# A change to a kernel

A Trainium2 kernel in raw Bass for eight cores. Each change is traced through the code before it is run; then its result is given, and at the end why.

## The inputs

From the reference program:

~~~python
D_MODEL = 2048
BATCH = 8
SEQ = 2048
DEPTH = 1
HEAD_DIM = 128
N_HEADS_SB = 8
N_HEADS_FOX = 8
D_SB = N_HEADS_SB * HEAD_DIM
D_FOX = N_HEADS_FOX * HEAD_DIM
D_FF = -(-8 * D_MODEL // (3 * 256)) * 256
Q_BLOCK = 128
RMS_EPS = 1e-6
SPLIT_SIZES = (D_SB, D_SB, D_SB, D_FOX, D_FOX, D_FOX, N_HEADS_FOX, D_MODEL, D_MODEL)
SPLIT_POINTS = (D_SB, 2 * D_SB, 3 * D_SB,
                3 * D_SB + D_FOX, 3 * D_SB + 2 * D_FOX, 3 * D_SB + 3 * D_FOX,
                3 * D_SB + 3 * D_FOX + N_HEADS_FOX,
                3 * D_SB + 3 * D_FOX + N_HEADS_FOX + D_MODEL)
D_IN = 3 * D_SB + 3 * D_FOX + N_HEADS_FOX + 2 * D_MODEL
kernel_name = "hybrid_stickbreak_forgetting_gated_block"
def setup_inputs(seed: int = 0) -> dict:
    key = jax.random.key(seed)
    ks = jax.random.split(key, 14)
    f32 = jnp.float32
    def dense(k, fan_in, fan_out):
        return jax.random.normal(k, (DEPTH, fan_in, fan_out), f32) * (fan_in ** -0.5)
    def gain(k):
        return 1.0 + 0.02 * jax.random.normal(k, (DEPTH, D_MODEL), f32)
    return {
        "x": jax.random.normal(ks[0], (BATCH, SEQ, D_MODEL), f32),
        "norm_mix_pre": gain(ks[1]),
        "norm_mix_post": gain(ks[2]),
        "w_in": dense(ks[3], D_MODEL, D_IN),
        "b_forget": 3.0 + 0.1 * jax.random.normal(ks[4], (DEPTH, N_HEADS_FOX), f32),
        "w_branch_sb": dense(ks[5], D_SB, D_MODEL),
        "w_branch_fox": dense(ks[6], D_FOX, D_MODEL),
        "w_out": dense(ks[7], D_MODEL, D_MODEL),
        "norm_ffn_pre": gain(ks[8]),
        "norm_ffn_post": gain(ks[9]),
        "w_ffn_gate": dense(ks[10], D_MODEL, D_FF),
        "w_ffn_up": dense(ks[11], D_MODEL, D_FF),
        "w_ffn_down": dense(ks[12], D_FF, D_MODEL),
    }
~~~

## The kernel

This version passes the check below. Parts that the changes do not touch are left out, as marked.

~~~python
import numpy as np
import ml_dtypes
from contextlib import ExitStack
import concourse.bass as bass
import concourse.mybir as mybir
from concourse.bass_utils import run_bass_kernel_spmd
F32 = mybir.dt.float32
BF16 = mybir.dt.bfloat16
AF = mybir.ActivationFunctionType
ALU = mybir.AluOpType
D = 2048
S = 2048
NH = 8
DH = 128
DFF = 5632
DIN = 10248
KC = D // 128
FC = DFF // 128
NB = S // 128
NCH = S // 512
EPS = 1e-6
SCALE = DH ** -0.5
COL_F = 6144
COL_GSB = 6152
COL_GFX = 8200
EPOCH = 30000
class Res:
    __slots__ = ("name", "w", "rs")
    def __init__(self, name):
        self.name = name
        self.w = None
        self.rs = {}
class DSem:
    __slots__ = ("sem", "count")
    def __init__(self, sem):
        self.sem = sem
        self.count = 0
class Eng:
    def __init__(self, kb, name):
        self.kb = kb
        self.name = name
        self.sem = kb.new_sem("e_" + name)
        self.own_sems = {self.sem}
        self.count = 0
        self.waited = {}
        self.prog = []
    def wait(self, ev):
        sem, val = ev
        if self.waited.get(sem, 0) >= val:
            return
        self.prog.append(("w", sem, val))
        self.waited[sem] = val
    def tick(self):
        if self.count >= EPOCH:
            self.sem = self.kb.new_sem("e_" + self.name)
            self.own_sems.add(self.sem)
            self.count = 0
        self.count += 1
        return (self.sem, self.count)
    def replay(self, eng):
        for it in self.prog:
            if it[0] == "w":
                eng.wait_ge(it[1], it[2])
            else:
                _, calls, sem, inc = it
# ... lines 66 to 72 left out
class KB:
    def __init__(self, nc, stack):
        self.nc = nc
        self.stack = stack
        self.nsem = 0
        self.pe = Eng(self, "pe")
        self.act = Eng(self, "act")
        self.dve = Eng(self, "dve")
        self.pool = Eng(self, "pool")
        self.sp = Eng(self, "sp")
    def new_sem(self, name):
        self.nsem += 1
        return self.stack.enter_context(self.nc.semaphore(f"{name}_{self.nsem}"))
    def dsem(self, name):
        return DSem(self.new_sem("d_" + name))
    @staticmethod
    def _deps(reads, writes):
        evs = []
        for r in reads:
            if r.w is not None:
                evs.append(r.w)
        for r in writes:
            if r.w is not None:
                evs.append(r.w)
            for s, v in r.rs.items():
                evs.append((s, v))
        return evs
    @staticmethod
    def _commit(ev, reads, writes):
        s, v = ev
        for r in reads:
            if r.rs.get(s, 0) < v:
                r.rs[s] = v
        for r in writes:
            r.w = ev
            r.rs = {}
    def op(self, E, meth, kw, reads=(), writes=()):
        return self.group(E, [(meth, kw)], reads, writes)
    def group(self, E, calls, reads=(), writes=()):
        for ev in self._deps(reads, writes):
            if E is self.pe and ev[0] in E.own_sems:
                continue
            E.wait(ev)
        ev = E.tick()
        E.prog.append(("o", list(calls), ev[0], 1))
        self._commit(ev, reads, writes)
        return ev
    def dma(self, Q, ds, out, in_, reads=(), writes=()):
        return self.dma_multi(Q, ds, [(out, in_)], reads, writes)
    def dma_multi(self, Q, ds, pairs, reads=(), writes=()):
        for ev in self._deps(reads, writes):
            Q.wait(ev)
        Q.prog.append(("o", [("dma_start", dict(out=o, in_=i)) for o, i in pairs], ds.sem, 16))
        ds.count += 16 * len(pairs)
        ev = (ds.sem, ds.count)
        self._commit(ev, reads, writes)
        return ev
class Alloc:
    BASE = 16512
    LIMIT = 16512 + 212736
    def __init__(self, nc):
        self.nc = nc
        self.top = self.BASE
        self.n = 0
        self.live = []
        self.dead = []
    def mark(self):
        return self.top
    def release(self, m):
        keep = []
        for it in self.live:
            (self.dead if it[0] >= m else keep).append(it)
        self.live = keep
        self.top = m
    def kill(self, res):
        keep = []
        for it in self.live:
            (self.dead if it[2] is res else keep).append(it)
        self.live = keep
    def register(self, off, end, res):
        for (o, e, r) in self.dead:
            if o < end and off < e:
                evs = list(r.rs.items())
                if r.w is not None:
                    evs.append(r.w)
                for s_, v in evs:
                    if res.rs.get(s_, 0) < v:
                        res.rs[s_] = v
        self.live.append((off, end, res))
    def alloc(self, name, shape, dtype):
        nbytes = int(np.prod(shape[1:])) * (2 if dtype == BF16 else 4)
        off = (self.top + 63) // 64 * 64
        assert off + nbytes <= self.LIMIT, f"SBUF overflow allocating {name}: {off + nbytes - self.LIMIT} over"
        self.top = off + nbytes
        self.last_off = off
        self.last_end = off + nbytes
        self.n += 1
        return self.nc.alloc_sbuf_tensor_at(f"{name}_{self.n}", shape, dtype, offset=off)
class Filler:
    def __init__(self, items, nticks):
        self.items = list(items)
        self.left = max(1, nticks)
        self.credit = 0.0
    def tick(self, w=1):
        if self.items:
            self.credit += len(self.items) * min(1.0, w / max(1, self.left))
        self.left -= w
        while self.credit >= 1.0 - 1e-9 and self.items:
            self.items.pop(0)()
            self.credit -= 1.0
    def burst(self, k):
        for _ in range(k):
            if self.items:
                self.items.pop(0)()
    def flush(self):
        while self.items:
            self.items.pop(0)()
class Slot:
    def __init__(self, kb, name, shape, dtype, dma=False):
        self.t = kb.al.alloc(name, shape, dtype)
        self.r = Res(name)
        kb.al.register(kb.al.last_off, kb.al.last_end, self.r)
        self.ds = kb.dsem(name) if dma else None
        self.kb = kb
        self.name = name
        self.off = kb.al.last_off
    def view(self, shape, dtype):
        kb = self.kb
        kb.al.n += 1
        return kb.nc.alloc_sbuf_tensor_at(f"{self.name}_v{kb.al.n}", shape, dtype, offset=self.off)
class WStream:
    def __init__(self, kb, stage, q):
        self.kb = kb
        self.stage = list(stage)
        self.q = q
        self.ahead = 1
        self.far = 1
        self.hold = False
        self.ce = kb.dve
        self.items = []
# ... lines 213 to 215 left out
        self.nu = 0
    def add(self, src, dst, own=False):
        self.items.append((src, dst, own))
    def queue(self, q):
        self.q = q
        for sl in self.stage:
            sl.ds = self.kb.dsem(sl.name)
    def load(self):
        sl = self.stage[self.turn % len(self.stage)]
        self.turn += 1
        src = self.items[len(self.at)][0]
        self.kb.dma(self.q, sl.ds, sl.t[:, :, :].rearrange("p a b -> p (a b)"),
                    src.rearrange("p a b -> p (a b)"), writes=[sl.r])
        self.at.append(sl)
    def pump(self):
        kb = self.kb
        while self.nc < len(self.items):
            src, dst, own = self.items[self.nc]
            if self.nc >= self.nu + (self.far if own else self.ahead):
                break
            if len(self.at) == self.nc:
                self.load()
            sl = self.at[self.nc]
            kb.op(self.ce, "tensor_copy", dict(out=dst.t[:, :, :].rearrange("p a b -> p (a b)"),
                                              in_=sl.t[:, :, :].rearrange("p a b -> p (a b)")),
                  reads=[sl.r], writes=[dst.r])
            self.nc += 1
        while not self.hold and len(self.at) < min(len(self.items), self.nc + len(self.stage)):
            self.load()
    def use(self):
        dst = self.items[self.nu][1]
        self.nu += 1
        self.pump()
        return dst
def build_nc(debug=None, upto=99):
    nc = bass.Bass("TRN2", target_bir_lowering=False)
    G = {}
    G["wqkv_t"] = nc.dram_tensor("wqkv_t", [48, 128, KC, 128], F32, kind="ExternalInput").ap()
    G["wf_t"] = nc.dram_tensor("wf_t", [128, KC, 8], F32, kind="ExternalInput").ap()
    G["wg_t"] = nc.dram_tensor("wg_t", [32, 128, KC, 128], F32, kind="ExternalInput").ap()
    G["wb_t"] = nc.dram_tensor("wb_t", [KC, 128, 2 * NH, 128], F32, kind="ExternalInput").ap()
    G["wo_t"] = nc.dram_tensor("wo_t", [16, 128, 4, 512], F32, kind="ExternalInput").ap()
    G["wfg_t"] = nc.dram_tensor("wfg_t", [FC, 128, KC, 128], F32, kind="ExternalInput").ap()
    G["wfu_t"] = nc.dram_tensor("wfu_t", [FC, 128, KC, 128], F32, kind="ExternalInput").ap()
    G["wfd_t"] = nc.dram_tensor("wfd_t", [44, 128, 4, 512], F32, kind="ExternalInput").ap()
    G["bf_d"] = nc.dram_tensor("bfg", [128, 128], F32, kind="ExternalInput").ap()
    G["cbf_d"] = nc.dram_tensor("cbf", [128, 3 * 128], BF16, kind="ExternalInput").ap()
    G["cf_d"] = nc.dram_tensor("cf32", [128, 4 * 128 + 1], F32, kind="ExternalInput").ap()
    G["x"] = nc.dram_tensor("x", [S, D], F32, kind="ExternalInput").ap()
    G["grow"] = nc.dram_tensor("grow", [4, 128, D], F32, kind="ExternalInput").ap()
    G["out"] = nc.dram_tensor("out", [S, D], F32, kind="ExternalOutput").ap()
    G["OTs"] = nc.dram_tensor("OTs", [2 * NH, DH, S], BF16).ap()
    G["Ls"] = nc.dram_tensor("Ls", [NH, NB, 128], F32).ap()
    G["mixs"] = nc.dram_tensor("mixs", [S, D], F32).ap()
    G["hs"] = nc.dram_tensor("hs", [S, D], F32).ap()
    G["u2s"] = nc.dram_tensor("u2s", [S, D], BF16).ap()
    G["ffs"] = nc.dram_tensor("ffs", [S, D], F32).ap()
    G["dbg"] = None
    if debug is not None:
        G["dbg"] = {k: nc.dram_tensor("dbg_" + k, shp, dt, kind="ExternalOutput").ap()
                    for k, (shp, dt) in debug.items()}
    with ExitStack() as top:
        arena = top.enter_context(nc.sbuf_tensor("arena", [128, 212736], mybir.dt.uint8))
        kb = KB(nc, top)
        kb.al = Alloc(nc)
        banks = []
        pairs = []
        for i in range(4):
            t = top.enter_context(nc.psum_tensor(f"ps{i}", [128, 1024], F32))
# ... lines 285 to 290 left out
            def _(e):
                kb.sp.replay(e)
            @block.tensor
            def _(e):
                kb.pe.replay(e)
            @block.scalar
            def _(e):
                kb.act.replay(e)
            @block.vector
            def _(e):
                kb.dve.replay(e)
            @block.gpsimd
            def _(e):
                kb.pool.replay(e)
    return nc
def _emit(nc, kb, banks, pairs, G, upto):
    PE, ACT, DVE, POOL, SP = kb.pe, kb.act, kb.dve, kb.pool, kb.sp
    al = kb.al
    wqkv_t, wf_t, wg_t, wb_t, wo_t = G["wqkv_t"], G["wf_t"], G["wg_t"], G["wb_t"], G["wo_t"]
# ... lines 310 to 317 left out
    kb.dma(SP, cbf.ds, cbf.t[:, :], cbf_d, writes=[cbf.r])
    def small_loads():
        kb.dma(SP, bfg.ds, bfg.t[:, :], bf_d, writes=[bfg.r])
        kb.dma(SP, wf32.ds, wf32.t[:, :, :], wf_t, writes=[wf32.r])
# ... lines 322 to 338 left out
    wbf = [Slot(kb, f"wbf{i}", [128, KC, 128], BF16) for i in range(4)]
# ... lines 340 to 344 left out
    uTr = [Res(f"uT_{i}") for i in range(NB)]
    uTr[0], uTr[8] = uTh[0].r, uTh[1].r
# ... lines 347 to 349 left out
    uTg = [Res(f"uTg_{i}") for i in range(NB)]
    for i in range(NB):
        kb.al.live.append((uTh[i // 8].off, uTh[i // 8].off + KC * S, uTg[i]))
    m_att = al.mark()
    def uTs(k, a, b):
        hf = a // 1024
        return uTh[hf].t[:, k, a - hf * 1024:b - hf * 1024]
    def dump(name, src_ap, src_res, dst_ap=None):
        if dbg is None or name not in dbg:
            return
        ds = kb.dsem("dbg" + name)
        ev = kb.dma(SP, ds, dbg[name] if dst_ap is None else dst_ap, src_ap, reads=[src_res])
        final_events.append(ev)
    def finish():
        for ev in final_events:
            SP.wait(ev)
    def mk_qkv(par):
        q_ = Slot(kb, f"qT{par}", [128, S], BF16)
        k_ = Slot(kb, f"kT{par}", [128, S], BF16)
        v_ = Slot(kb, f"V{par}", [128, NB, 128], BF16)
        return (q_, k_, v_)
    m_q = al.mark()
    al.top = al.LIMIT - 6 * S
    qkv = [mk_qkv(0)]
    al.top = m_q
    al.LIMIT -= 6 * S
    NXS = 5
# ... lines 377 to 386 left out
    def xload(i):
        kb.dma(SP, xs[i % NXS].ds, xs[i % NXS].t[:, :], xn[i * 128:(i + 1) * 128, :], writes=[xs[i % NXS].r])
    def front_block(i):
        x, u = xs[i % NXS], ut[i % 2]
        kb.op(ACT, "activation", dict(out=sqj.t[:, :], in_=x.t[:, :], func=AF.Square, accum_out=rs1.t[:, i:i + 1]),
              reads=[x.r], writes=[sqj.r, rs1r[i]])
        kb.op(ACT, "activation", dict(out=rs1.t[:, 16 + i:17 + i], in_=rs1.t[:, i:i + 1], func=AF.Ln, scale=1.0 / D,
                                      bias=eps_f), reads=[cf.r], writes=[rs1r[i]])
        kb.op(ACT, "activation", dict(out=rs1.t[:, 32 + i:33 + i], in_=rs1.t[:, 16 + i:17 + i], func=AF.Exp, scale=-0.5),
              writes=[rs1r[i]])
        kb.op(DVE, "scalar_tensor_tensor", dict(out=u.t[:, :], in0=x.t[:, :], scalar=rs1.t[:, 32 + i:33 + i],
                                                in1=g1.t[:, :], op0=ALU.mult, op1=ALU.mult),
              reads=[x.r, rs1r[i], g1.r], writes=[u.r])
        if i + NXS < NB:
            xload(i + NXS)
    def front_turn(i):
        u = ut[i % 2]
        hf, c0 = i // 8, (i % 8) * 128
        for g in range(2):
            bt, br_ = banks[(2, 3, 6, 7)[2 * (i % 2) + g]]
            btb = bt[:, :].bitcast(BF16)
            kb.group(PE, [("transpose", dict(out=btb[:, k * 128:(k + 1) * 128],
                                             in_=u.t[:, (8 * g + k) * 128:(8 * g + k + 1) * 128],
                                             identity=ident_bf)) for k in range(8)],
                     reads=[u.r, cbf.r], writes=[br_])
            src = btb[:, 0:1024].rearrange("p (a b) -> p a b", b=128)
            dst = uTh[hf].t[:, 8 * g:8 * g + 8, c0:c0 + 128]
            if g == 0:
                kb.op(ACT, "activation", dict(out=dst, in_=src, func=AF.Copy), writes=[br_, uTr[i]])
            else:
                kb.op(DVE, "tensor_copy", dict(out=dst, in_=src), writes=[br_, uTg[i]])
    bF, rF = banks[4]
    def f_block(blk):
        calls = [("matmul", dict(out=bF[:, blk:128:NB], lhsT=uTs(k, blk * 128, (blk + 1) * 128),
                                 rhs=wfb.t[:, k, :], start=(k == 0), stop=(k == KC - 1))) for k in range(KC)]
        kb.group(PE, calls, reads=[uTr[blk], uTg[blk], wfb.r], writes=[rF])
    evq = []
    clock = {"t": 0, "row": 0, "step": 0, "defer": False}
    def run_evq(bank=None, before=1 << 30):
        for it in list(evq):
            if it[2] < before and (bank is None or it[0] == bank):
                evq.remove(it)
                it[1]()
    def take_bank(i):
        run_evq(bank=i)
        return banks[i]
    def defer(bank, fn):
        if clock["defer"]:
            evq.append((bank, fn, clock["step"]))
        else:
            fn()
    def copy_out(bank, dst, src, sc, wr):
        if clock["defer"]:
            evq.append((bank, lambda: kb.op(ACT, "activation", dict(out=dst, in_=src, func=AF.Copy, scale=sc), writes=wr),
                        clock["step"]))
        else:
            kb.op(DVE, "tensor_scalar", dict(out=dst, in0=src, scalar1=sc, scalar2=None, op0=ALU.mult), writes=wr)
    def at(off, *a, **kw):
        sv = al.top
        al.top = off
        sl = Slot(kb, *a, **kw)
        assert sl.off == off
        al.top = sv
        return sl
# ... lines 451 to 466 left out
        def g1_():
            i_ = cnt["p"] % 2
            bt, br_ = take_bank(i_)
            cnt["p"] += 1
            kb.op(PE, "matmul", dict(out=bt[:, 0:128], lhsT=zf.t[:, :], rhs=tri_f, start=True, stop=True),
                  reads=[zf.r, cf.r], writes=[br_])
            copy_out(i_, za.t[:, :], bt[:, 0:128], 1.0, [br_, za.r])
            gt["i"] = i_
        def g2_():
            run_evq(bank=gt["i"])
            i_ = cnt["p"] % 2
            bt, br_ = take_bank(i_)
            cnt["p"] += 1
            kb.op(PE, "matmul", dict(out=bt[:, 0:128], lhsT=pre_f, rhs=za.t[:, :], start=True, stop=True),
                  reads=[za.r, cf.r], writes=[br_])
            copy_out(i_, mx.t[:, 0:1], bt[:, 127:128], 1.0, [br_, mx.r])
            gt["i"] = i_
        def g3_():
            run_evq(bank=gt["i"])
            kb.op(DVE, "tensor_scalar", dict(out=cumL.t[:, :], in0=za.t[:, :], scalar1=mx.t[:, 0:1], scalar2=None,
                                             op0=ALU.add), reads=[za.r, mx.r], writes=[cumL.r])
            kb.dma(POOL, cumL.ds, Ls.rearrange("h b t -> (h b) t"), cumL.t[:, :], reads=[cumL.r], writes=[L_res])
        return g0, [g1_, g2_, g3_]
    L_res = Res("Ls")
    def proj_items(par, w3=None):
        qT, kT, V = qkv[par]
        got = {}
        def wsl(j):
            if w3 is not None:
                return w3[j]
            if j not in got:
                got[j] = ws.use()
            return got[j]
        def qk_item(j, dst, tc, sc):
            st_ = {}
            def half(a):
                def f():
                    w = wsl(j)
                    if a == 0:
                        st_["i"] = cnt["p"] % 2
                        st_["b"] = take_bank(st_["i"])
                        cnt["p"] += 1
                    bt, br_ = st_["b"]
                    kb.group(PE, [("matmul", dict(out=bt[:, :], lhsT=w.t[:, k, :],
                                                  rhs=uTs(k, tc * 512, (tc + 1) * 512),
                                                  start=(k == 0), stop=(k == KC - 1))) for k in range(8 * a, 8 * a + 8)],
                             reads=[w.r] + uTr[4 * tc:4 * tc + 4] + uTg[4 * tc:4 * tc + 4], writes=[br_])
                    if a == 1:
                        copy_out(st_["i"], dst.t[:, tc * 512:(tc + 1) * 512], bt[:, :], sc, [br_, dst.r])
                return f
            return [half(0), half(1)]
        def v_item(g):
            st_ = {}
            def half(a):
                def f():
                    w = wsl(2)
                    if a == 0:
                        st_["i"] = cnt["p"] % 2
                        st_["b"] = take_bank(st_["i"])
                        cnt["p"] += 1
                    bt, br_ = st_["b"]
                    calls = []
                    for j in (2 * a, 2 * a + 1):
                        blk = 4 * g + j
                        calls += [("matmul", dict(out=bt[:, j * 128:(j + 1) * 128], lhsT=uTs(k, blk * 128, (blk + 1) * 128),
                                                  rhs=w.t[:, k, :], start=(k == 0), stop=(k == KC - 1))) for k in range(KC)]
                    kb.group(PE, calls, reads=[w.r] + uTr[4 * g:4 * g + 4] + uTg[4 * g:4 * g + 4], writes=[br_])
                    if a == 1:
                        copy_out(st_["i"], V.t[:, 4 * g:4 * g + 4, :].rearrange("p a b -> p (a b)"), bt[:, :], 1.0,
                                 [br_, V.r])
                return f
            return [half(0), half(1)]
        kits = sum([qk_item(0, kT, tc, 1.0) for tc in range(NCH)], [])
        qits = sum([qk_item(1, qT, tc, SCALE) for tc in range(NCH)], [])
        vits = sum([v_item(g) for g in range(NCH)], [])
        return kits, qits, vits
    ws = WStream(kb, wst + [wsx], SP)
    ws.ahead = 3
    ws.hold = True
    for hh in range(2 * NH):
        br_, h_ = divmod(hh, NH)
        for j in (1, 0, 2):
            ws.add(wqkv_t[br_ * 24 + j * 8 + h_], wbf[len(ws.items) % 4])
    xload(0)
    kb.dma(SP, g1.ds, g1.t[:, :], grow[0], writes=[g1.r])
    for i in range(1, 4):
        xload(i)
    small_loads()
    for _ in range(3):
        ws.load()
    ws.stage.pop()
    ws.turn = 0
    ws.ce = POOL
    ws.pump()
    ws.ce = DVE
    xload(4)
    kits = qits = vits = None
    todo = []
    kb.op(POOL, "memset", dict(ap=Pr.t[:, :], constant=1.0), writes=[Pr.r])
    kb.op(DVE, "memset", dict(ap=rs1.t[:, 63:64], constant=1.0), writes=[rs1.r])
    kb.op(ACT, "activation", dict(out=rs1.t[:, 63:64], in_=rs1.t[:, 63:64], func=AF.Exp, scale=-0.5), writes=[rs1.r])
    front_block(0)
    for i in range(NB):
        if i + 1 < NB:
            front_block(i + 1)
        front_turn(i)
        if i == 2:
            kb.op(DVE, "tensor_copy", dict(out=wfb.t[:, :, :], in_=wf32.t[:, :, :]), reads=[wf32.r], writes=[wfb.r])
            ws.ahead = 0
            kits, qits, vits = proj_items(0, [ws.use() for _ in range(3)])
        if i == 11:
            ws.hold = False
            ws.pump()
        if i == 14:
            ws.ahead = 1
            ws.pump()
        for it in todo[:3]:
            it()
        del todo[:3]
        if i % 4 == 3:
            tc = i // 4
            todo += [lambda b_=b_: f_block(b_) for b_ in range(4 * tc, 4 * tc + 4)]
            todo += kits[2 * tc:2 * tc + 2] + vits[2 * tc:2 * tc + 2] + qits[2 * tc:2 * tc + 2]
            if i == 3:
                for it in todo:
                    it()
                todo = []
    for it in todo:
        it()
    al.release(m_q)
    Ost = [Slot(kb, f"Ost{i}", [128, 512], BF16, dma=True) for i in range(2)]
    qkv.append(mk_qkv(1))
    WT1 = Slot(kb, "WT1", [128, 16, 512], BF16)
    WT = [WT0, WT1]
    WTr = [[WT[e].r] + [Res(f"WT{e}_{r}") for r in range(1, 4)] for e in range(2)]
    for e in range(2):
        for r_ in WTr[e][1:]:
            kb.al.register(WT[e].off, WT[e].off + (12 + 4 * e) * 1024, r_)
    Wr = [Slot(kb, f"W{i}", [128, S], BF16, dma=True) for i in range(4)]
    WrH = [[w_.r, Res(f"W{i}h")] for i, w_ in enumerate(Wr)]
    for i, w_ in enumerate(Wr):
        kb.al.register(w_.off, w_.off + 2 * S, WrH[i][1])
    fx = {"past8": False, "Lhi": Slot(kb, "Lhi", [128, 1024], F32, dma=True),
          "Llo": [Slot(kb, f"Llo{i}", [128, 1024], F32, dma=True) for i in range(2)]}
    m_row = al.mark()
    g0_, gits = gate_items()
    g0_()
    ws.queue(POOL)
    ws.ahead = 2
    ws.pump()
    kp = [Slot(kb, f"kp{i}", [128, S], F32) for i in range(2)]
    def fox_setup():
        al.release(m_row)
        fx["lg"] = [Slot(kb, f"lg{i}", [128, S], F32) for i in range(2)]
    def loadL(h, part):
        if h >= NH:
            return
        sl = fx["Lhi"] if part else fx["Llo"][h % 2]
        src = Ls[h:h + 1, 8 * part:8 * part + 8, :].rearrange("h b t -> h (b t)").broadcast_to([128, 1024])
        kb.dma(POOL, sl.ds, sl.t[:, :], src, reads=[L_res], writes=[sl.r])
    pieces = []
    for hx in range(2 * NH):
# ... lines 629 to 635 left out
    G_ = len(pieces)
    zp = [pairs[1], pairs[2]]
    pvq = []
    late = []
    LAG = 6500
    def Zp(g):
        hx, i, a, b, last = pieces[g]
        qT, kT, V = qkv[hx % 2]
# ... lines 644 to 653 left out
        kb.group(PE, calls, reads=[qT.r, kT.r, cbf.r], writes=rs)
    def turn(hx, i, row):
# ... lines 656 to 661 left out
        for ev in kb._deps(rd, wr):
            SP.wait(ev)
        SP.prog.append(("o", [("dma_start_transpose", dict(out=WT[e].t[:, 0:i + 1, r * 128:(r + 1) * 128],
                                                           in_=w.t[:, 0:(i + 1) * 128]))], ds.sem, 16))
# ... lines 666 to 671 left out
    def PV(hx, c, b0, st_):
        e = c % 2
        V = qkv[hx % 2][2]
# ... lines 675 to 687 left out
            def ev():
                kb.op(ACT, "activation", dict(out=ost.t[:, :], in_=bO[:, :], func=AF.Copy), writes=[rO, ost.r])
                kb.dma(POOL, ost.ds, OTs[hx, :, c * 512:(c + 1) * 512], ost.t[:, :], reads=[ost.r], writes=[OT_res[hx][c]])
            defer(st_["i"], ev)
    def X_sb(g):
# ... lines 693 to 699 left out
        kb.op(ACT, "activation", dict(out=w_.t[:, a:b], in_=t[:, 0:b - a], func=AF.Sigmoid),
              writes=rs + [wh[1 if a else 0]])
        if last:
            kb.op(DVE, "tensor_tensor_scan", dict(out=Pr.t[:, n - 2::-1], data0=k_.t[:, n - 1:0:-1],
                                                  data1=k_.t[:, n - 1:0:-1], initial=1.0, op0=ALU.mult, op1=ALU.min),
                  reads=[k_.r], writes=[Pr.r])
            kb.op(DVE, "tensor_tensor", dict(out=w_.t[:, 0:n], in0=w_.t[:, 0:n], in1=Pr.t[:, 0:n], op=ALU.mult),
                  reads=[Pr.r], writes=wh)
            turn(hx, i, row)
            clock["row"] += 1
    def X_fox(g):
        hx, i, a, b, last = pieces[g]
        h = hx - NH
        t, rs = zp[g % 2]
        row = clock["row"]
        lg, w_, wh = fx["lg"][row % 2], Wr[row % 4], WrH[row % 4]
        n = 128 * (i + 1)
        p = row % 2
        L = fx["Lhi"] if a else fx["Llo"][h % 2]
        kb.op(DVE, "tensor_tensor", dict(out=lg.t[:, a:b], in0=t[:, 0:b - a], in1=L.t[:, 0:b - a], op=ALU.add),
              reads=[L.r], writes=rs + [lg.r])
        if not last:
            return
        nm = mx.t[:, p * 8 + 2:p * 8 + 3]
        kb.op(DVE, "tensor_reduce", dict(out=nm, in_=lg.t[:, 0:n], axis=mybir.AxisListType.X, op=ALU.max, negate=True),
              reads=[lg.r], writes=[mxr[p]])
        den = mx.t[:, p * 8 + 3:p * 8 + 4]
        kb.op(ACT, "activation", dict(out=w_.t[:, 0:n], in_=lg.t[:, 0:n], func=AF.Exp, bias=nm, accum_out=den),
              reads=[lg.r, mxr[p]], writes=wh + [dnr[p]])
        if late:
            late.pop(0)()
        def norm(row=row, den=den, p=p, n=n, w_=w_, wh=wh, hx=hx, i=i):
            rc = mx.t[:, p * 8 + 4:p * 8 + 5]
            kb.op(DVE, "reciprocal", dict(out=rc, in_=den), reads=[dnr[p]], writes=[rcr[p]])
            kb.op(ACT, "activation", dict(out=w_.t[:, 0:n], in_=w_.t[:, 0:n], func=AF.Copy, scale=rc),
                  reads=[rcr[p]], writes=wh)
            turn(hx, i, row)
        late.append(norm)
        clock["row"] += 1
        if i == 8:
            loadL(h + 1, 1)
            fx["past8"] = True
        if h == NH - 1 and i == 7:
            for s_ in fx["lg"]:
                al.kill(s_.r)
            ot_early(range(4, 9))
        if h == NH - 1 and i == 5:
            assert not any(p_[2] == 1 for p_ in pvq)
            for r_ in WTr[1]:
                al.kill(r_)
# ... lines 750 to 755 left out
    def weight(g):
        hx, i, a, b, last = pieces[g]
        return b - a + 300
    sgT = []
    gseq = [(0, 0), (0, 1), (1, 0), (1, 1), (2, 0)]
    OTo = [m_att + 1024 * k_ for k_ in (22, 24, 26, 28, 62, 64, 70, 72, 74, 16, 18, 20, 54, 56, 58, 60)]
    OTt = {}
    def ot_load(h, hf):
        kb.dma(POOL, OTt[h].ds, OTt[h].t[:, :], OTs[h, :, hf * 1024:(hf + 1) * 1024],
               reads=[OT_res[h][2 * hf + i] for i in range(2)], writes=[OTt[h].r])
    def ot_early(hs):
        for h in hs:
            OTt[h] = at(OTo[h], f"OT{h}", [128, 1024], BF16, dma=True)
        for h in hs:
            ot_load(h, 0)
# ... lines 771 to 784 left out
    def gate_pre_items(gi):
        st_ = {}
        out_ = []
        for tc in range(2):
            for a in range(2):
                def f(tc=tc, a=a):
                    if not sgT:
                        pre_gates()
                    if gi == 4 and len(sgT) == 8:
                        assert fx["past8"]
                        al.kill(fx["Lhi"].r)
                        for i_ in range(2):
                            sgT.append(at(fx["Lhi"].off + 2048 * i_, f"sg{8 + i_}", [128, 512], F32))
                    if tc == 0 and a == 0:
                        st_["w"] = ws.use()
                    w = st_["w"]
                    if a == 0:
                        st_["i"] = cnt["p"] % 2
                        st_["b"] = take_bank(st_["i"])
                        cnt["p"] += 1
                    bt, br_ = st_["b"]
                    kb.group(PE, [("matmul", dict(out=bt[:, :], lhsT=w.t[:, k, :], rhs=uTs(k, tc * 512, (tc + 1) * 512),
                                                  start=(k == 0), stop=(k == KC - 1))) for k in range(8 * a, 8 * a + 8)],
                             reads=[w.r] + uTr[4 * tc:4 * tc + 4] + uTg[4 * tc:4 * tc + 4], writes=[br_])
                    if a == 1:
                        sg = sgT[2 * gi + tc]
                        defer(st_["i"], lambda: kb.op(ACT, "activation", dict(out=sg.t[:, :], in_=bt[:, :], func=AF.Copy),
                                                      writes=[br_, sg.r]))
                out_.append(f)
        return out_
    def new_filler(hx):
        items = []
        if hx + 1 < 2 * NH:
            k_, q_, v_ = proj_items((hx + 1) % 2)
            items = k_ + q_ + v_
        else:
            items = [lambda: None] * 4 + sum([gate_pre_items(gi) for gi in range(len(gseq))], [])
        if hx == 0:
            items[16:16] = [gits[2]]
            items[12:12] = [gits[1]]
            items[8:8] = [gits[0]]
        if hx == 2 * NH - 2:
            for n_, (c, j) in enumerate(gseq + [(2, 1)]):
                ws.add(wg_t[c + j * KC], wbf[n_ % 4])
        return Filler(items, 24 * 300 + 17408)
    filler = new_filler(0)
    filler.burst(1)
    Zp(0)
    Zp(1)
    clock["defer"] = True
    for g in range(G_):
        hx = pieces[g][0]
        clock["step"] = g
        if hx == NH and pieces[g][1] == NB - 1 and pieces[g][2]:
            fox_setup()
        if g == 30:
            loadL(0, 1)
            loadL(0, 0)
            loadL(1, 0)
        if hx < NH:
            X_sb(g)
            run_evq(before=g)
        else:
            run_evq(before=g)
            X_fox(g)
        if g + 2 < G_:
            if pieces[g + 2][0] != pieces[g + 1][0]:
                filler.flush()
                run_evq()
                filler = new_filler(pieces[g + 2][0])
            filler.tick(weight(g + 2))
            Zp(g + 2)
        clock["t"] += weight(g)
        if pvq and pvq[0][0] <= clock["t"]:
            pvq.pop(0)[1]()
    filler.flush()
    for f_ in late:
        f_()
    while pvq:
        pvq.pop(0)[1]()
    run_evq()
    clock["defer"] = False
    al.release(m_att)
    al.LIMIT += 6 * S
    if upto <= 3:
        return finish()
    TH = 1024
    TB = TH // 128
    mix_res = [[Res(f"mix{t}_{n}") for n in range(4)] for t in range(NB)]
    ff_res = [[Res(f"ff{t}_{n}") for n in range(4)] for t in range(NB)]
    h_res = [Res(f"h{t}") for t in range(NB)]
    u2_res = [Res(f"u2{t}") for t in range(NB)]
    nofill = Filler([], 1)
    mK = al.mark()
    for r_ in (WT0.r, Pr.r) + tuple(WTr[0]):
        al.kill(r_)
    al.top = mX
    ws.stage.append(Slot(kb, "wst2", [128, KC, 128], F32, dma=True))
    ws.turn = 2
    ring = wbf + [Slot(kb, f"wbf{4 + i}", [128, KC, 128], BF16) for i in range(2)]
    al.top = mK
    ws.queue(SP)
    ws.hold = True
    back = []
    for hf in range(2):
        for c in range(KC + 2):
            back += [wg_t[c + j * KC] for j in range(2) if c < KC] + ([wb_t[c - 2]] if c >= 2 else [])
        back += [wo_t[i] for i in range(16)]
    for hf in range(2):
        for f in range(FC):
            back += [wfg_t[f], wfu_t[f]]
        back += [wfd_t[i] for i in range(44 if hf == 0 else 33)]
    for n_, src in enumerate(back):
        if n_ >= 6:
            ws.add(src, ring[(2, 4, 5, 3, 0, 1)[n_ % 6]])
    def rstd_cols(src, dst, c0, c1, fresh):
        kb.op(ACT, "activation", dict(out=dst.t[:, c0:c1], in_=src, func=AF.Ln, scale=1.0 / D, bias=eps_f),
              reads=[cf.r] + fresh, writes=[dst.r])
        kb.op(ACT, "activation", dict(out=dst.t[:, c0:c1], in_=dst.t[:, c0:c1], func=AF.Exp, scale=-0.5),
              writes=[dst.r])
    def load_grow(i):
        g_ = Slot(kb, f"grow{i}", [128, D], F32, dma=True)
        kb.dma(POOL, g_.ds, g_.t[:, :], grow[i], writes=[g_.r])
        return g_
    def P5(hf, filler, pre):
        t0 = hf * TH
        sg = list(pre)
        if not pre:
            sg = [at(al.LIMIT - 6 * S + 2048 * i, f"sg{i}", [128, 512], F32) for i in range(6)]
            sg += [at(m_att + 1024 * k_, "sgm", [128, 512], F32) for k_ in (50, 52, 46, 48)]
        sg += [at(m_att + 1024 * k_, "sgm", [128, 512], F32) for k_ in (66, 68)]
        for h in range(2 * NH):
            if not (pre and h < 9):
                if hf == 0:
                    OTt[h] = at(OTo[h], f"OT{h}", [128, 1024], BF16, dma=True)
                ot_load(h, hf)
        for s_ in pre:
            kb.op(ACT, "activation", dict(out=s_.t[:, :], in_=s_.t[:, :], func=AF.Sigmoid), writes=[s_.r])
        def tile(c, j, tc):
            return sg[(4 * c + 2 * j + tc) % 12]
        def gate(c, j):
            w = ws.use()
            for tc in range(2):
                bt, br_ = banks[2 * j + tc]
                tsl = (t0 + tc * 512, t0 + (tc + 1) * 512)
                kb.group(PE, [("matmul", dict(out=bt[:, :], lhsT=w.t[:, k, :], rhs=uTs(k, *tsl),
                                              start=(k == 0), stop=(k == KC - 1))) for k in range(KC)],
                         reads=[w.r, uTh[hf].r], writes=[br_])
                s_ = tile(c, j, tc)
                kb.op(ACT, "activation", dict(out=s_.t[:, :], in_=bt[:, :], func=AF.Sigmoid), writes=[br_, s_.r])
        def branch(c):
            w = ws.use()
            for j in range(2):
                for tc in range(2):
                    hsl = slice(tc * 512, (tc + 1) * 512)
                    bt, br_ = banks[4 + 2 * j + tc]
                    s_ = tile(c, j, tc)
                    kb.group(PE, [("matmul", dict(out=bt[:, :], lhsT=w.t[:, j * NH + k, :],
                                                  rhs=OTt[j * NH + k].t[:, hsl],
                                                  start=(k == 0), stop=(k == NH - 1))) for k in range(NH)],
                             reads=[w.r] + [OTt[j * NH + k].r for k in range(NH)], writes=[br_])
                    kb.op(DVE, "tensor_tensor", dict(out=s_.t[:, :], in0=bt[:, :], in1=s_.t[:, :],
                                                     op=ALU.mult), writes=[br_, s_.r])
                    if j == 1:
                        s0 = tile(c, 0, tc)
                        kb.op(POOL, "tensor_tensor", dict(out=Mg[c // 4].t[:, c % 4, hsl], in0=s0.t[:, :], in1=s_.t[:, :],
                                                          op=ALU.add), reads=[s0.r, s_.r], writes=[Mg[c // 4].r])
            filler.tick()
        for c in range(KC + 2):
            for j in range(2):
                if c < KC and not (pre and (c, j) in gseq):
                    gate(c, j)
            if pre and c == 2:
                ws.hold = False
                ws.ahead = 4
            if c >= 2:
                branch(c - 2)
        filler.flush()
    def evac(hf, tb, n, gt, st, junk, col, dram, res):
        bt, br_ = banks[tb]
        kb.op(DVE, "tensor_tensor", dict(out=st.t[:, :], in0=bt[:, :], in1=gt.t[:, n * 512:(n + 1) * 512], op=ALU.mult),
              reads=[gt.r], writes=[br_, st.r])
        kb.op(ACT, "activation", dict(out=junk.t[:, :], in_=bt[:, :], func=AF.Square,
                                      accum_out=ssum.t[:, col:col + 1]), writes=[br_, junk.r, ssum.r])
        if dram is not None:
            t_ = hf * TB + tb
            kb.dma(POOL, st.ds, dram[t_ * 128:(t_ + 1) * 128, n * 512:(n + 1) * 512], st.t[:, :],
                   reads=[st.r], writes=[res[t_][n]])
    NST = 5
    def OUTP(hf, lhs, lr, ng, gt, dram, res, rcol, mid, nchunks=4, buf=None):
        st, junk = buf or ([Slot(kb, f"ost{i}", [128, 512], F32, dma=True) for i in range(NST)],
                           Slot(kb, "junk", [128, 512], BF16))
        cnt_ = 0
        for n in range(nchunks):
            for g in range(ng):
                w = ws.use()
                for tb in range(TB):
                    bt, br_ = banks[tb]
                    kb.group(PE, [("matmul", dict(out=bt[:, :], lhsT=lhs(g, k)[:, tb * 128:(tb + 1) * 128],
                                                  rhs=w.t[:, :, :].rearrange("p a b -> p (a b)")[:, k * 512:(k + 1) * 512],
                                                  start=(g == 0 and k == 0), stop=(g == ng - 1 and k == 3)))
                                  for k in range(4)], reads=[w.r, lr[g]], writes=[br_])
                    if g == ng - 1:
# ... lines 988 to 990 left out
        if nchunks == 4:
            kb.op(DVE, "tensor_reduce", dict(out=rst.t[:, 56:64], in_=ssum.t[:, 0:32].rearrange("p (a b) -> p a b", b=4),
                                             axis=mybir.AxisListType.X, op=ALU.add), reads=[ssum.r], writes=[rst.r])
            rstd_cols(rst.t[:, 56:64], rst, rcol, rcol + 8, [])
        return st, junk
# ... lines 996 to 1002 left out
        items = []
# ... lines 1004 to 1006 left out
            def load():
                kb.dma(POOL, hb.ds, hb.t[:, :], mixs[rows, :], reads=mix_res[t_], writes=[hb.r])
                kb.dma(POOL, xb.ds, xb.t[:, :], xn[rows, :], writes=[xb.r])
            def work():
                kb.op(DVE, "scalar_tensor_tensor", dict(out=hb.t[:, :], in0=hb.t[:, :], scalar=rst.t[:, rcol + tb:rcol + tb + 1],
                                                        in1=xb.t[:, :], op0=ALU.mult, op1=ALU.add),
                      reads=[rst.r, xb.r], writes=[hb.r])
                kb.op(ACT, "activation", dict(out=ub[:, :], in_=hb.t[:, :], func=AF.Square, accum_out=st1.t[:, 0:1]),
                      reads=[hb.r], writes=[xb.r, st1.r])
                kb.dma(POOL, hb.ds, hs[rows, :], hb.t[:, :], reads=[hb.r], writes=[h_res[t_]])
                rstd_cols(st1.t[:, 0:1], st1, 1, 2, [])
                kb.op(DVE, "scalar_tensor_tensor", dict(out=ub[:, :], in0=hb.t[:, :], scalar=st1.t[:, 1:2],
                                                        in1=g2.t[:, :], op0=ALU.mult, op1=ALU.mult),
                      reads=[hb.r, st1.r, g2.r], writes=[xb.r])
                kb.dma(POOL, us, u2s[rows, :], ub[:, :], reads=[xb.r], writes=[u2_res[t_]])
# ... lines 1022 to 1026 left out
    def load_u2T(hf, tb, u2T, u2Tr):
        t_ = hf * TB + tb
        for ev in kb._deps([u2_res[t_]], [u2Tr[tb]]):
            SP.wait(ev)
        ds = tsem[tb]
        SP.prog.append(("o", [("dma_start_transpose", dict(out=u2T.t[:, :, tb * 128:(tb + 1) * 128],
                                                           in_=u2s[t_ * 128:(t_ + 1) * 128, :]))], ds.sem, 16))
        ds.count += 16
        kb._commit((ds.sem, ds.count), [u2_res[t_]], [u2Tr[tb]])
    def GATEUP(hf, u2T, u2Tr, aT, Ar, filler):
        sg = [Slot(kb, f"sg{i}", [128, 512], F32) for i in range(2)]
        for f in range(FC):
# ... lines 1039 to 1061 left out
        items = []
        def mk(tb):
            t_ = hf * TB + tb
            rows = slice(t_ * 128, (t_ + 1) * 128)
            def load():
                kb.dma(POOL, fb.ds, fb.t[:, :], ffs[rows, :], reads=ff_res[t_], writes=[fb.r])
                kb.dma(POOL, hb.ds, hb.t[:, :], hs[rows, :], reads=[h_res[t_]], writes=[hb.r])
            def work():
                kb.op(DVE, "scalar_tensor_tensor", dict(out=fb.t[:, :], in0=fb.t[:, :], scalar=rst.t[:, rcol + tb:rcol + tb + 1],
                                                        in1=hb.t[:, :], op0=ALU.mult, op1=ALU.add),
                      reads=[rst.r, hb.r], writes=[fb.r])
                final_events.append(kb.dma(POOL, fb.ds, out[rows, :], fb.t[:, :], reads=[fb.r]))
            return [load, work]
# ... lines 1075 to 1077 left out
    def nomid(n, g):
        return None
# ... lines 1080 to 1104 left out
    def mid1(n, g):
        if 4 * n + g in turns:
            load_u2T(0, turns.index(4 * n + g), u2T, u2Tr)
    turns = (1, 3, 5, 7, 9, 11, 12, 13)
    for m_ in Mg:
# ... lines 1110 to 1120 left out
    def mid2(n, g):
        if n >= 1 and g in (2, 5, 8):
            k = (n - 1) * 3 + g // 3
            if k < TB:
                load_u2T(1, k, u2T, u2Tr)
# ... lines 1126 to 1139 left out
    def mid3(n, g):
        if n == 2:
            ws.far = 4 + g
# ... lines 1143 to 1156 left out
    def lastload(tb):
        t_ = TB + tb
        rows = slice(t_ * 128, (t_ + 1) * 128)
        f_, h_ = fb[tb % 3], hb[tb % 3]
        kb.dma(POOL, h_.ds, h_.t[:, :], hs[rows, :], reads=[h_res[t_]], writes=[h_.r])
        kb.dma(POOL, f_.ds, f_.t[:, 0:1536], ffs[rows, 0:1536], reads=ff_res[t_][0:3], writes=fq[tb % 3])
# ... lines 1163 to 1170 left out
        bt, br_ = banks[tb]
# ... lines 1172 to 1198 left out
    before = (j // NB == s // NB) & (j % NB < s % NB)
# ... lines 1200 to 1203 left out
def make_in_maps(inputs, cores):
# ... lines 1205 to 1209 left out
    def tiles(w):
        w = np.asarray(w, np.float32)
        K_, N_ = w.shape
        return np.ascontiguousarray(w.reshape(K_ // 128, 128, N_ // 128, 128).transpose(2, 1, 0, 3))
    def wide(w):
        w = np.asarray(w, np.float32)
        K_, N_ = w.shape
        t = w.reshape(K_ // 512, 4, 128, N_ // 512, 512).transpose(3, 0, 2, 1, 4)
        return np.ascontiguousarray(t.reshape(-1, 128, 4, 512))
# ... lines 1219 to 1240 left out
def kernel(**inputs):
    nc = build_nc()
    in_maps = make_in_maps(inputs, list(range(8)))
    res = run_bass_kernel_spmd(nc, in_maps, core_ids=list(range(8)))
    out = np.stack([np.asarray(r["out"], np.float32) for r in res.results])
    return out
~~~

## The check

Each version is built for the chip and then run in the instruction-level simulator with its race detector on. The run must end, and the outputs must be finite and agree with the reference within bounds. A version can fail by a data race, a semaphore race, a deadlock, NaN or inf, wrong values, a read of memory that it has not written, or a refusal by the build. The simulator fills memory that was never written with NaN and refuses most reads of bytes that still belong to an earlier tile.

## Change 1, to the kernel above

~~~diff
--- before.py
+++ after.py
@@ -540,6 +540,23 @@
         qits = sum([qk_item(1, qT, tc, SCALE) for tc in range(NCH)], [])
         vits = sum([v_item(g) for g in range(NCH)], [])
         return kits, qits, vits
+    def front_items(w3):
+        qT, kT, V = qkv[0]
+        def qk(i, b, w, dst, sc):
+            bt, br_ = banks[b]
+            kb.group(PE, [("matmul", dict(out=bt[:, i % 4 * 128:(i % 4 + 1) * 128], lhsT=w.t[:, k, :],
+                                          rhs=uTs(k, i * 128, (i + 1) * 128), start=(k == 0), stop=(k == KC - 1)))
+                          for k in range(KC)], reads=[w.r, uTr[i], uTg[i]], writes=[br_])
+            if i % 4 == 3:
+                copy_out(b, dst.t[:, (i - 3) * 128:(i + 1) * 128], bt[:, :], sc, [br_, dst.r])
+        def v(i):
+            bt, br_ = banks[1]
+            kb.group(PE, [("matmul", dict(out=bt[:, i % 4 * 128:(i % 4 + 1) * 128], lhsT=uTs(k, i * 128, (i + 1) * 128),
+                                          rhs=w3[2].t[:, k, :], start=(k == 0), stop=(k == KC - 1)))
+                          for k in range(KC)], reads=[w3[2].r, uTr[i], uTg[i]], writes=[br_])
+            if i % 4 == 3:
+                copy_out(1, V.t[:, i - 3:i + 1, :].rearrange("p a b -> p (a b)"), bt[:, :], 1.0, [br_, V.r])
+        return {"K": lambda i: qk(i, 0, w3[0], kT, 1.0), "Q": lambda i: qk(i, 5, w3[1], qT, SCALE), "V": v, "F": f_block}
     ws = WStream(kb, wst + [wsx], SP)
     ws.ahead = 3
     ws.hold = True
@@ -549,10 +566,9 @@
             ws.add(wqkv_t[br_ * 24 + j * 8 + h_], wbf[len(ws.items) % 4])
     xload(0)
     kb.dma(SP, g1.ds, g1.t[:, :], grow[0], writes=[g1.r])
+    small_loads()
     for i in range(1, 4):
         xload(i)
-    small_loads()
-    for _ in range(3):
         ws.load()
     ws.stage.pop()
     ws.turn = 0
@@ -560,39 +576,37 @@
     ws.pump()
     ws.ce = DVE
     xload(4)
-    kits = qits = vits = None
-    todo = []
+    ws.ahead = 0
+    fi = front_items([ws.use() for _ in range(3)])
     kb.op(POOL, "memset", dict(ap=Pr.t[:, :], constant=1.0), writes=[Pr.r])
     kb.op(DVE, "memset", dict(ap=rs1.t[:, 63:64], constant=1.0), writes=[rs1.r])
     kb.op(ACT, "activation", dict(out=rs1.t[:, 63:64], in_=rs1.t[:, 63:64], func=AF.Exp, scale=-0.5), writes=[rs1.r])
+    FSEQ = {1: "K0 F0 K1 F1", 2: "Q0 Q1 K2 F2 Q2", 3: "V0 V1 V2 K3 F3 Q3"}
+    todo = []
+    for i in range(4, NB):
+        todo += [f"{n_}{i}" for n_ in "KFQV"]
+    todo = ["V3"] + todo
     front_block(0)
     for i in range(NB):
         if i + 1 < NB:
             front_block(i + 1)
         front_turn(i)
-        if i == 2:
+        if i == 0:
             kb.op(DVE, "tensor_copy", dict(out=wfb.t[:, :, :], in_=wf32.t[:, :, :]), reads=[wf32.r], writes=[wfb.r])
-            ws.ahead = 0
-            kits, qits, vits = proj_items(0, [ws.use() for _ in range(3)])
         if i == 11:
             ws.hold = False
             ws.pump()
         if i == 14:
             ws.ahead = 1
             ws.pump()
-        for it in todo[:3]:
-            it()
-        del todo[:3]
-        if i % 4 == 3:
-            tc = i // 4
-            todo += [lambda b_=b_: f_block(b_) for b_ in range(4 * tc, 4 * tc + 4)]
-            todo += kits[2 * tc:2 * tc + 2] + vits[2 * tc:2 * tc + 2] + qits[2 * tc:2 * tc + 2]
-            if i == 3:
-                for it in todo:
-                    it()
-                todo = []
-    for it in todo:
-        it()
+        if i < 4:
+            its = FSEQ.get(i, "").split()
+        else:
+            m_ = todo.index(f"V{i}") + 1 - min(i - 3, 4)
+            its = todo[:m_] if i < NB - 1 else list(todo)
+            del todo[:len(its)]
+        for it in list(its):
+            fi[it[0]](int(it[1:]))
     al.release(m_q)
     Ost = [Slot(kb, f"Ost{i}", [128, 512], BF16, dma=True) for i in range(2)]
     qkv.append(mk_qkv(1))
@@ -718,6 +732,9 @@
         L = fx["Lhi"] if a else fx["Llo"][h % 2]
         kb.op(DVE, "tensor_tensor", dict(out=lg.t[:, a:b], in0=t[:, 0:b - a], in1=L.t[:, 0:b - a], op=ALU.add),
               reads=[L.r], writes=rs + [lg.r])
+        head_end = i == NB - 1
+        if late and head_end:
+            late.pop(0)()
         if not last:
             return
         nm = mx.t[:, p * 8 + 2:p * 8 + 3]
@@ -812,6 +829,7 @@
                                                       writes=[br_, sg.r]))
                 out_.append(f)
         return out_
+    tail_items = []
     def new_filler(hx):
         items = []
         if hx + 1 < 2 * NH:
@@ -819,6 +837,8 @@
             items = k_ + q_ + v_
         else:
             items = [lambda: None] * 4 + sum([gate_pre_items(gi) for gi in range(len(gseq))], [])
+            tail_items.extend(items[-4:])
+            items = items[:-4]
         if hx == 0:
             items[16:16] = [gits[2]]
             items[12:12] = [gits[1]]
@@ -826,6 +846,8 @@
         if hx == 2 * NH - 2:
             for n_, (c, j) in enumerate(gseq + [(2, 1)]):
                 ws.add(wg_t[c + j * KC], wbf[n_ % 4])
+            ws.add(wb_t[0], wbf[2])
+            ws.add(wb_t[1], wbf[3])
         return Filler(items, 24 * 300 + 17408)
     filler = new_filler(0)
     filler.burst(1)
@@ -860,8 +882,11 @@
     filler.flush()
     for f_ in late:
         f_()
-    while pvq:
+    while len(pvq) > 1:
         pvq.pop(0)[1]()
+    for it in tail_items:
+        it()
+    pvq.pop(0)[1]()
     run_evq()
     clock["defer"] = False
     al.release(m_att)
@@ -883,7 +908,6 @@
     ws.turn = 2
     ring = wbf + [Slot(kb, f"wbf{4 + i}", [128, KC, 128], BF16) for i in range(2)]
     al.top = mK
-    ws.queue(SP)
     ws.hold = True
     back = []
     for hf in range(2):
@@ -894,9 +918,10 @@
         for f in range(FC):
             back += [wfg_t[f], wfu_t[f]]
         back += [wfd_t[i] for i in range(44 if hf == 0 else 33)]
+    back.insert(7, back.pop(9))
     for n_, src in enumerate(back):
-        if n_ >= 6:
-            ws.add(src, ring[(2, 4, 5, 3, 0, 1)[n_ % 6]])
+        if n_ >= 8:
+            ws.add(src, ring[(n_ + 2) % 6])
     def rstd_cols(src, dst, c0, c1, fresh):
         kb.op(ACT, "activation", dict(out=dst.t[:, c0:c1], in_=src, func=AF.Ln, scale=1.0 / D, bias=eps_f),
               reads=[cf.r] + fresh, writes=[dst.r])
@@ -932,9 +957,9 @@
                          reads=[w.r, uTh[hf].r], writes=[br_])
                 s_ = tile(c, j, tc)
                 kb.op(ACT, "activation", dict(out=s_.t[:, :], in_=bt[:, :], func=AF.Sigmoid), writes=[br_, s_.r])
-        def branch(c):
-            w = ws.use()
-            for j in range(2):
+        def branch(c, w=None, js=(0, 1)):
+            w = w or ws.use()
+            for j in js:
                 for tc in range(2):
                     hsl = slice(tc * 512, (tc + 1) * 512)
                     bt, br_ = banks[4 + 2 * j + tc]
@@ -949,15 +974,23 @@
                         s0 = tile(c, 0, tc)
                         kb.op(POOL, "tensor_tensor", dict(out=Mg[c // 4].t[:, c % 4, hsl], in0=s0.t[:, :], in1=s_.t[:, :],
                                                           op=ALU.add), reads=[s0.r, s_.r], writes=[Mg[c // 4].r])
-            filler.tick()
-        for c in range(KC + 2):
+            if 1 in js:
+                filler.tick()
+        if pre:
+            gate(2, 1)
+            w01 = [ws.use(), ws.use()]
             for j in range(2):
-                if c < KC and not (pre and (c, j) in gseq):
+                for c in range(2):
+                    branch(c, w01[c], (j,))
+            ws.queue(SP)
+            ws.hold = False
+            ws.ahead = 4
+            ws.pump()
+        for c in range(3 if pre else 0, KC + 2):
+            for j in range(2):
+                if c < KC:
                     gate(c, j)
-            if pre and c == 2:
-                ws.hold = False
-                ws.ahead = 4
-            if c >= 2:
+            if c >= (4 if pre else 2):
                 branch(c - 2)
         filler.flush()
     def evac(hf, tb, n, gt, st, junk, col, dram, res):
~~~

### Trace

1. Hunks in order.
 - `front_items`: projections of head 0 per 128-token block; banks 0 (K), 5 (Q), 1 (V), 4 (F).
 - `small_loads()` moves up; `ws.load()` alternates with `xload(1..3)`.
 - `ws.use()` three times before the loop; `FSEQ`/`todo` lists; `wfb` cast at `i == 0`.
 - `X_fox`: pops `late` at the first chance when `i == NB - 1`.
 - `tail_items`: the last four gate items of the last filler move to after the loop, before the last `pvq` entry.
 - `wb_t[0]`, `wb_t[1]` go to wbf2, wbf3; `back` is reordered; ring is `(n_ + 2) % 6` from `n_ >= 8`.
 - `ws.queue(SP)` moves into `P5`; `branch` takes `w` and `js`; the loop starts at c = 3 when `pre`.

2. Weight loads. `for i in range(1, 4)` gives exactly three `ws.load()` calls, into the two `wst` slots and `wsx`, before `ws.stage.pop()`. `ws.pump()` with `ahead = 3` casts items 0, 1, 2 into wbf0..2. With `ahead = 0` the three `use()` calls meet `3 >= nu` and break, so nothing is overwritten. Items are added as j = 1, 0, 2, so `w3[0]` is K, `w3[1]` Q, `w3[2]` V, as `front_items` reads them.

3. Block order by hand.
 - i = 1: K0 F0 K1 F1; turns 0 and 1 are emitted, and `wfb` was written at i = 0.
 - i = 2: Q0 Q1 K2 F2 Q2. i = 3: V0 V1 V2 K3 F3 Q3.
 - i = 4: index of V4 is 4, so m_ = 5 − 1 = 4: V3 K4 F4 Q4.
 - i = 5: V4 K5 F5. i = 6: Q5 V5 K6. i = 7: F6 Q6 V6. i = 8: K7 F7 Q7 V7, steady afterwards.
 - i = 15 takes the whole list.
 Each kind ascends, every block is read after its `front_turn`, and the reads name `uTr[i], uTg[i]`, the two writers of the block. Each item is emitted once.

4. PSUM in the front. Does `start=(k == 0)` on column group 1 harm group 0 of the same bank? The Trainium skill's PSUM page says `first_mm` clears bits, not data, and every group of 16 matmuls ends before the next begins in that bank. The finished columns keep their sums. The copy at `i % 4 == 3` lists `br_` as a write, so K4 waits for the copy of K0..K3. `front_turn` uses 2, 3, 6, 7, so 0, 1, 4, 5 are free of it. Bank 5 is later part of `pairs[2]`; the lines building the pair are left out, but Zp writes through its list `rs`.
 `clock["defer"]` is False here, so copies are DVE operations from PSUM to SBUF, which is legal. `cnt["p"]` no longer advances in the front; the old 12 takes left the same parity.

5. `X_fox` early pop. Which end of a head is `i == NB - 1`? `fox_setup` runs on `i == NB - 1` with a truthy `a`, and it must create `lg` before first use; so the piece a = 1024 of row 15 comes first, and i = 15 starts a head despite the name `head_end`. The popped function is row 0 of the previous head. Its operands are bound by default arguments, and its reads and writes are tracked by `dnr[p]`, `rcr[p]`, `wh`. At the second piece `late` is empty, so the later `if late` does nothing. The turn and its PV only move earlier, which leaves more room before the V of that parity is projected again. For hx = 8, `late` is empty.

6. Last filler. Items are 4 no-ops plus 5 × 4; `items[-4:]` is gi = 4 and 20 remain. The tail runs after `filler.flush()`, so no half item is open. At that point gi = 4 sees `len(sgT) == 8`, kills Lhi and registers sg8, sg9 over it. `past8` is long set.
 Can the tail destroy a PV in progress? It takes both banks 0 and 1. `take_bank` first runs any deferred evacuation of that bank, so a finished result still held there is safe. The final `pvq` entry is c = 0, which covers four key blocks; it takes its own bank only if it is a whole PV. PV's body and the push in `turn` are partly left out, so the number of parts per chunk is not visible; nothing printed shows c = 0 split. PV of c = 0 was pushed by the `late` loop just before, so the final `pop(0)` finds an entry. The trailing `run_evq()` stores the remaining sg tiles and Ost before `P5`.

7. Bank sharing under the slower filler. A tick of 1324 with 20 items over 24608 gives about 1.08 items, so between two successive pops at large rows an open half still closes. For head 14, c = 1 and c = 0 are pushed about 2480 apart, at least one step. The filler's items run in order, so they do not take an open bank twice.

8. Weight ring around the switch. Items 48..53 are wg in wbf0, 1, 2, 3, 0, 1; items 54, 55 are wb0, wb1 in wbf2, wbf3. Tail use of 52 copies 53 and 54 (`ahead = 2`). In `P5`: `gate(2, 1)` uses 53 and copies 55 into wbf3. Use of 54: item 56 is loaded into wst2 (`turn = 2`) and cast into wbf4; use of 55: item 57 goes through stage 0 into wbf5. Thus wbf2 and wbf3 are intact for the four branch calls, emitted before item 60 writes ring[2]. `pump` performs those loads in spite of `hold`, because the demand branch calls `load()` directly.
 `wb_t` tiles are [128, 16, 128], the staging shape.

9. Source order. `back` has 6 wb0, 7 wg(3,0), 8 wg(3,1), 9 wb1; the insert gives 6 wb0, 7 wb1, 8 wg(3,0), 9 wg(3,1), 10 wg(4,0), 11 wg(4,1), 12 wb2. The calls are gate(2,1), wb0, wb1, gate(3,0), gate(3,1), gate(4,0), gate(4,1), branch(2): equal. c = 17 ends with branch(15); half 1 follows the untouched order. With `ahead = 4` and six slots, item m + 6 is not written while m is still to be issued.

10. DMA semaphores. wst2 starts with its own semaphore on POOL, then `ws.queue(SP)` gives all three slots new ones at count 0. Old events stay in each `Res`, and the next load waits on the reader of the slot. The Trainium skill's DMA page asks for one semaphore per in-flight slot, and that holds. The number of semaphores is unchanged.

11. Tiles in `P5`. gate(2,1) fills 10, 11; branch j = 0 of c = 0, 1 uses 0, 1, 4, 5; j = 1 uses 2, 3, 6, 7 and adds. gate(3) rewrites 0..3 afterwards, gate(4) 4..7, branch(2) reads 8..11 before gate(5) writes them. Every write lists `s_.r`, so it waits for the POOL add. Banks 4..7 are reused through `br_`. `w or ws.use()` is safe, as `Slot` defines no truth method. `filler.tick()` still runs 16 times.

12. Deadlock. All waits name events emitted earlier, so the five queues have a common order; moving loads to POOL for two items keeps that.

13. Weighing. No fault stands. The riskiest new access is the tail taking banks 0 and 1 ahead of the last PV; `run_evq(bank=i)` in `take_bank` first runs what is deferred there and c = 0 is the only entry left, with the unseen split of PV as the residual doubt. The forecast is a pass.

Verdict before the run: it passes the check (chance of passing: 83 in 100).

### Result

The version passed the check.

## Why change 1 passed

A near version read memory that it had not written, or went out of bounds:

~~~text
RuntimeError: Attempt to read data for psum tensor ps2 (id: 3) accessed memory that's partially uninitialized
~~~

From that version to this one:

~~~diff
--- before.py
+++ after.py
@@ -604,5 +604,5 @@
         else:
             m_ = todo.index(f"V{i}") + 1 - min(i - 3, 4)
-            its = todo[:m_] if i < NB - 1 else todo
+            its = todo[:m_] if i < NB - 1 else list(todo)
             del todo[:len(its)]
         for it in list(its):
~~~

The fragile place is the last trip of the front loop. Trips 8 to 14 each emit the four items of the preceding block, so at `i = 15` `todo` still holds eight: K14 F14 Q14 V14 K15 F15 Q15 V15. This version takes `list(todo)`, a separate list, so `del todo[:len(its)]` empties only `todo` and all eight are issued.

In the near version `its` is `todo` itself. The `del` empties both names, and `list(its)`, taken afterwards, copies an empty list. Earlier trips were safe because `todo[:m_]` is already a copy.

The message names `ps2`. Two 512-column banks per `ps{i}` tensor, counted in order, put banks 4 and 5 there; the lines that list the banks are left out. F14 and F15 write columns `bF[:, blk:128:NB]` of bank 4, so 16 of its 128 gate columns stay unwritten. The K, Q and V copies of the last group sit behind `if i % 4 == 3` in the same dropped items, so bank 5 is not read for that group. The read that failed is therefore likely `g0`'s read of bank 4 in `gate_items`; that line is left out and the message does not name the instruction. The deciding rule is Python's list aliasing, in the code; the simulator's rule on unwritten memory reports it.

On a chip. No chip run of this version is shown, and a pass in the simulator leaves that open.

The trace in hindsight. The forecast was right. Step 3 decided it: its hand-run order is correct, and "i = 15 takes the whole list" holds. It did not test whether `its` survives `del todo[:len(its)]`, the line on which "Each item is emitted once" depends.

One clause of step 12 is false: "moving loads to POOL for two items". Four items move: 54 and 55 (`wb_t[0]`, `wb_t[1]`), now added before the switch, and 56 and 57, loaded before `ws.queue(SP)` in `P5`. The deadlock argument does not depend on the count.

One sentence of step 8 is false too: "Tail use of 52 copies 53 and 54". With `ahead = 2`, the use of 51 sets `nu` to 52 and already copies item 53; the use of 52 copies only item 54. The slip is harmless, since wbf1 last held item 49, whose matmuls are emitted before the use of 51.

Step 6 rested on left-out parts of `PV` and `turn` for the split of c = 0, and step 4 on the unseen pair construction. The pass shows that the tail's use of banks 0 and 1 does no damage in the simulator.

To carry over. When a change drains a work list by taking items and then deleting them from it, check on the last trip whether the taken name is a copy or the list itself, and count the items issued after the delete.
